# A change to a kernel

A Trainium2 kernel in Tile. Each change is traced through the code before it is run; then its result is given, and at the end why.

## The inputs

From the reference program:

~~~python
D_MODEL = 1024
BATCH = 1
SEQ = 1024
DEPTH = 1
DEC_BATCH = 1
DEC_SEQ = 1024
PAST_LEN = 128
GRID_W = 64
GLA_HEADS = 4
GLA_DK = 64
GLA_DV = 128
GLA_KEY = GLA_HEADS * GLA_DK
GLA_VAL = GLA_HEADS * GLA_DV
GLA_RANK = 16
GLA_TAU = 16.0
GLA_CHUNK = 64
POOL_GROUPS = 4
POOL_GC = 64
POOL_WIDTH = POOL_GROUPS * POOL_GC
POOL_WINDOWS = (2, 4, 8, 16)
NA_HEADS = 4
NA_HD = 64
NA_WIDTH = NA_HEADS * NA_HD
NA_WIN_R = 8
NA_WIN_C = 16
N_BRANCH = 3
D_FF = -(-8 * D_MODEL // (3 * 256)) * 256
DEEPNORM_ALPHA = (2 * DEPTH) ** 0.25
DEEPNORM_BETA = (8 * DEPTH) ** -0.25
LN_EPS = 1e-5
RMS_EPS = 1e-6
IN_SIZES = (GLA_KEY, GLA_KEY, GLA_VAL, GLA_VAL, 2 * GLA_RANK, POOL_WIDTH, 3 * NA_WIDTH, N_BRANCH * D_MODEL)
D_IN = sum(IN_SIZES)
IN_OFFSETS = [int(v) for v in np.cumsum(IN_SIZES)[:-1]]
kernel_name = 'hybrid_gla_pool_natten_encoder'
_first_inputs = setup_inputs
_narrow_inputs = setup_inputs
~~~

The reference program's inputs, by name, type and shape:

~~~text
x_prompt: float32 [1, 1024, 1024]
x_sample: float32 [1, 1024, 1024]
w_in: float32 [1, 1024, 5664]
gla_up_f: float32 [1, 16, 256]
gla_up_b: float32 [1, 16, 256]
gla_bias_f: float32 [1, 256]
gla_bias_b: float32 [1, 256]
gla_norm: float32 [1, 128]
pool_w: float32 [1, 4, 64, 64]
pool_scale: float32 [1, 256]
na_rpb: float32 [1, 4, 15, 31]
w_br_a: float32 [1, 512, 1024]
w_br_b: float32 [1, 256, 1024]
w_br_c: float32 [1, 256, 1024]
w_out: float32 [1, 1024, 1024]
ln1_g: float32 [1, 1024]
ln1_b: float32 [1, 1024]
w_gate: float32 [1, 1024, 2816]
w_up: float32 [1, 1024, 2816]
w_down: float32 [1, 2816, 1024]
ln2_g: float32 [1, 1024]
ln2_b: float32 [1, 1024]
~~~

## The kernel

This version passes the check below. Parts that the changes do not touch are left out, as marked.

~~~python
from collections import deque
import numpy as np
import concourse.bass as bass
import concourse.tile as tile
from concourse import mybir
F32 = mybir.dt.float32
F32R = mybir.dt.float32r
U32 = mybir.dt.uint32
AF = mybir.ActivationFunctionType
ALU = mybir.AluOpType
PSUM = bass.MemoryType.PSUM
DRAM = bass.MemoryType.DRAM
# ... lines 13 to 16 left out
NF = DFF // 128
# ... lines 18 to 22 left out
MM512 = 0.227
NPAGES = 94
NRAW = 7
NP = NF // 2
AHEAD = 0.5
PREP = 7.0
class Pair:
    def __init__(self, hi, lo):
        self.hi, self.lo = hi, lo
# ... lines 32 to 51 stand in the diff
        self.const, self.pgp, self.small, self.ps, self.dram = pools
        self.side = Side()
        self.order = []
        self.raws = []
        self.n_dma = 0
        self.n_prep = 0
        self.n_split = 0
        self.n_done = 0
# ... lines 60 to 65 stand in the diff
        return self.ps.tile([128, 512], F32, tag=tag, name="ps_" + tag)
    def tiny(self, shape, name, bufs=4):
        return self.small.tile(shape, F32, tag=name, name=name, bufs=bufs)
    def mm3(self, out, a, b, start, stop, **kw):
        mm = self.nc.tensor.matmul
        mm(out, a[0], b[0], start=start, stop=False, **kw)
        mm(out, a[0], b[1], start=False, stop=False, **kw)
        mm(out, a[1], b[0], start=False, stop=stop, **kw)
    def split_psum(self, ps, hi, lo):
        self.nc.scalar.copy(hi, ps)
        self.nc.vector.tensor_tensor(out=lo, in0=ps, in1=hi, op=ALU.subtract)
    def unit(self, src, shape):
        _, a, b = shape
        per = max(1, 512 // b)
        raws = []
        for a0 in range(0, a, per):
            n = min(per, a - a0)
            for b0 in range(0, b, 512):
                w = min(512, b - b0)
                if isinstance(src, list):
                    part = [(x[:, a0:a0 + n, :], c0, c) for x, c0, c in src]
                else:
# ... lines 88 to 114 stand in the diff
            return
        q, i = u["q"], u["i"]
        B = lambda k, j: q["blocks"][k, j]["raw"]
        tmp, a = q["tmp"], q["blocks"][1, 1]["n"]
        def comb(name, x, y):
            p = self.page("wt").rearrange("p (a b) -> p a b", a=a)
# ... lines 121 to 128 stand in the diff
            comb(4, B(2, 1), tmp[6])
        elif i != 5:
            tmp[i] = B(*{1: (1, 1), 2: (2, 1), 3: (2, 2)}[i])
    def split_unit(self, u):
# ... lines 133 to 143 stand in the diff
        if u["nb"] > 1:
            i = k * u["nb"] + c0 // 512
            j = 0
            c0 = c0 % 512
        else:
            i, j = k // u["per"], k % u["per"]
        return u["hi"][i][:, j, c0:c0 + n], u["lo"][i][:, j, c0:c0 + n]
    def chunk(self, us, fn, units=(), ahead=AHEAD):
        self.chunks.append(dict(us=us, fn=fn, units=list(units), ahead=ahead))
    def hook(self, fn):
        self.chunk(0.0, fn)
    def run(self):
        order = []
        t = 0.0
        seen = set()
        for c in self.chunks:
            c["t"] = t
            for u in c["units"]:
                if id(u) not in seen:
                    seen.add(id(u))
                    u["t"] = t - u.get("lead", 0.0)
                    order.append(u)
            t += c["us"]
        order.sort(key=lambda u: u["t"])
        self.order = order
        known = {}
        for u in order:
            for r in u["raws"]:
                if id(r) not in known:
                    known[id(r)] = len(self.raws)
                    r["users"] = 0
                    self.raws.append(r)
                r["users"] += 1
# ... lines 177 to 183 stand in the diff
        while self.n_split < len(order) and order[self.n_split]["t"] <= upto:
            u = order[self.n_split]
            self.advance_prep(self.n_split + 1)
            self.split_unit(u)
            self.n_split += 1
            for r in u["raws"]:
                r["users"] -= 1
# ... lines 191 to 200 stand in the diff
            if "q" in u:
                self.fetch(u["need"])
                self.prepare(u)
            elif self.n_prep == self.n_split:
                self.fetch(u["need"])
            else:
                break
            self.n_prep += 1
    def fetch(self, n):
        while self.n_dma < n:
            self.dma_raw(self.raws[self.n_dma])
            self.n_dma += 1
    def ct(self, shape, name, dt=F32):
        return self.const.tile(shape, dt, tag=name, name=name)
    def const_gla(self):
        nc, ins, ct, q = self.nc, self.ins, self.ct, self.nc.gpsimd
        self.up = ct([128, 4, 128], "up", F32R)
        raw = self.page("upr")
        raw3 = raw.rearrange("p (h c) -> p h c", h=4)
        nc.vector.memset(raw, 0.0)
        self.zb = ct([128, 4], "zb")
        for i, n in enumerate("fb"):
# ... lines 223 to 233 left out
        def fin():
            nc.scalar.copy(self.up, raw3)
            for p in (32, 96):
                sl = slice(p, p + 32)
                nc.vector.tensor_tensor(out=self.up[sl], in0=raw3[sl], in1=self.up[sl], op=ALU.subtract)
# ... lines 239 to 252 left out
    def const_misc(self):
# ... lines 254 to 257 left out
        for i, ws in enumerate(((2, 4), (8, 16))):
            for g, wd in enumerate(ws):
# ... lines 260 to 267 left out
    def const_na(self):
# ... lines 269 to 282 left out
        for i in range(3):
            t = ct([128, 2, 128], f"qb{i}", F32R)
            nc.gpsimd.memset(t.bitcast(F32), 0.0)
            self.qb.append(t)
# ... lines 287 to 298 left out
            def f():
                b = self.bank("s")
                g = self.G[pr][hf][:, j0:j0 + 7, :]
                nc.tensor.matmul(b[:, 0:280], mt[:, 128:256], g.rearrange("p j c -> p (j c)"), start=True, stop=True)
                nc.vector.tensor_copy(g, b[:, 0:280].rearrange("p (j c) -> p j c", j=7))
                bc = lambda x: x.rearrange("p (o c) -> p o c", o=1).to_broadcast([128, 7, 40])
                nc.vector.copy_predicated(g, bc(outm[:, 40 * hf:40 * hf + 40]), bc(mt[:, 0:40]))
# ... lines 306 to 315 left out
            def f():
                b = self.bank("s")
                for i in range(4):
                    src = st[4 * half + i, k // 4][:, (k % 4) * 128:(k % 4) * 128 + 128]
                    self.nc.tensor.transpose(b[:, i * 128:(i + 1) * 128], src, self.ident)
                hi, lo = self.page("xTh", F32R), self.page("xTl", F32R)
                self.split_psum(b, hi, lo)
                S.xT[k][half] = Pair(hi, lo)
# ... lines 324 to 331 left out
    def fm_product(self, b, u, xT, th, last=True):
        for k in range(NK):
            p = xT[k][th]
            self.mm3(b, self.w(u, k, 0, 128), (p.hi, p.lo), k == 0, k == NK - 1)
            if k == 3 or (last and k == 7):
                self.side.tick(12 * MM512)
    def fm_unit(self, S, c0, evac):
        u = self.unit(self.w_cols("w_in", c0, 128), [128, NK, 128])
        for th in range(2):
            def f(th=th):
                b = self.bank("m")
                self.fm_product(b, u, S.xT, th, False)
                evac(b, th)
                self.side.tick(12 * MM512)
            self.chunk(24 * MM512, f, [u])
    def tm_block(self, S, c0, evac):
        us = [self.unit(self.w_cols("w_in", c0, 256, 4 * i, 4), [128, 4, 256]) for i in range(2)]
        def part(tp):
            def f():
                b = self.bank("m")
                for t in (2 * tp, 2 * tp + 1):
                    o = b[:, (t % 2) * 256:(t % 2) * 256 + 256]
                    for k in range(NK):
                        self.mm3(o, self.xt(S, k, t), self.w(us[k // 4], k % 4, 0, 256), k == 0, k == NK - 1)
                    if t % 2 == 0:
                        self.side.tick(12 * MM512)
                evac(b, tp)
                self.side.tick(12 * MM512)
            return f
        for tp in range(4):
            self.chunk(24 * MM512, part(tp), us)
    def cv_lr(self, S, first):
        nc = self.nc
        S.lrT = [None, None]
        S.cv = self.dram.tile([T, 256], F32, tag="cv", name="cv")
        banks = {}
        ks = ((0, 3), (3, 3), (6, 2))
        for hf in range(2):
            if hf and first:
                self.hook(self.side.drain)
            for i, (k0, n) in enumerate(ks):
# ... lines 373 to 375 left out
                for j in range(2):
                    def f(i=i, j=j, k0=k0, n=n, u=u, hf=hf):
                        for t in (4 * hf + 2 * j, 4 * hf + 2 * j + 1):
                            if i == 0:
                                banks[t] = self.bank("m")
                            for kk in range(n):
                                k = k0 + kk
                                self.mm3(banks[t][:, 0:288], self.xt(S, k, t), self.w(u, kk, 0, 288), k == 0, k == NK - 1)
                            if i == 2:
                                self.cv_evac(S, banks.pop(t), t)
                        self.side.tick(2 * n * 3 * 0.123)
                    self.chunk(2 * n * 3 * 0.123, f, [u], 2.5)
    def cv_evac(self, S, b, t):
# ... lines 389 to 394 left out
        src = b[:, 256:288].rearrange("p (d r) -> p d r", d=2)
        nc.vector.tensor_copy(lr[:, :, 0:16], src)
        nc.vector.tensor_copy(lr[:, :, 32:48], src)
        nc.vector.tensor_tensor(out=lr[:, :, 16:32], in0=src, in1=lr[:, :, 0:16], op=ALU.subtract)
# ... lines 399 to 404 left out
        if t % 4 == 3:
# ... lines 406 to 419 left out
            S.lr_steps.append(step)
    def z_steps(self, S, h):
        nc = self.nc
        st = {}
        def z1():
            st["t"], st["a"] = [], []
            for th in range(2):
# ... lines 427 to 432 left out
                st["t"].append(t)
                st["a"].append(a)
# ... lines 435 to 440 left out
        def z4(th):
            def f():
                a, t = st["a"][th], st["t"][th]
                v = self.page("zv")
                st.setdefault("v", []).append(v)
                v4 = v.rearrange("p (j l) -> p j l", j=4)
                nc.gpsimd.memset(v4[:, :, 63:64], 0.0)
                for j in range(4):
                    o = j * 128
                    nc.vector.tensor_tensor_scan(out=v[:, o + 64:o + 128], data0=a[:, o + 64:o + 128],
                                                 data1=t[:, o + 64:o + 128], initial=0.0, op0=ALU.add, op1=ALU.subtract)
                    r = slice(o + 63, o if o else 0, -1)
                    nc.vector.tensor_tensor_scan(out=self.rev(v, o, o + 63), data0=self.rev(t, o + 1, o + 64),
                                                 data1=self.rev(a, o + 1, o + 64), initial=0.0, op0=ALU.add, op1=ALU.subtract)
            return f
        def z5():
            c = self.tiny([128, 8], "zc")
            e = self.tiny([128, 8], "ze")
            for th in range(2):
                a, t, v = (x[th].rearrange("p (j l) -> p j l", j=4) for x in (st["a"], st["t"], st["v"]))
                cs = c[:, 4 * th:4 * th + 4].rearrange("p (j l) -> p j l", l=1)
                nc.vector.tensor_tensor(out=cs, in0=a[:, :, 0:1], in1=t[:, :, 0:1], op=ALU.subtract)
                nc.vector.tensor_tensor(out=cs, in0=cs, in1=v[:, :, 0:1], op=ALU.subtract)
# ... lines 464 to 471 left out
            for v in st["v"]:
# ... lines 473 to 475 left out
                S.ek[h].append(ek)
                S.eq[h].append(v)
# ... lines 478 to 484 left out
    def qk_evac(self, S, pr, which):
        nc = self.nc
        def f(b, th):
            for i in range(2):
                h = 2 * pr + i
                d = S.q if which == "q" else S.k
                e = (S.eq if which == "q" else S.ek)[h][th]
                o = self.page(which + "s")
                d[h].append(o)
                for z in range(2):
                    src = b[64 * i:64 * i + 64, :]
                    sl = slice(64 * z, 64 * z + 64)
                    if which == "q":
                        nc.vector.scalar_tensor_tensor(out=o[sl], in0=src, scalar=0.125, in1=e[sl], op0=ALU.mult, op1=ALU.mult)
                    else:
                        nc.vector.tensor_tensor(out=o[sl], in0=src, in1=e[sl], op=ALU.mult)
            if th == 1:
                for i in range(2):
                    (S.eq if which == "q" else S.ek).pop(2 * pr + i)
        return f
    def v_evac(self, S, pr):
        def f(b, tp):
            p = self.page("v")
            self.nc.scalar.copy(p, b)
            S.v[pr].append(p)
        return f
    def og_evac(self, S, pr):
        nc = self.nc
        def f(b, tp):
            t = self.page("ogt")
            nc.scalar.activation(t, b, AF.Tanh, scale=0.5)
            nc.vector.scalar_tensor_tensor(out=t, in0=t, scalar=1.0, in1=b, op0=ALU.add, op1=ALU.mult)
            t4 = t.rearrange("p (i c) -> p i c", c=128)
            g = self.gn.rearrange("p (o c) -> p o c", o=1).to_broadcast([128, 4, 128])
            nc.gpsimd.tensor_tensor(out=t4, in0=t4, in1=g, op=ALU.mult)
            S.og[pr].append(t)
        return f
    def gla_steps(self, S, h):
# ... lines 523 to 528 left out
        def g1(b_):
            def f():
                b = self.bank("s")
                for j in range(4 * b_, 4 * b_ + 4):
                    nc.tensor.transpose(b[:, (j % 4) * 128:(j % 4) * 128 + 128], blk(S.k[h], j), self.ident)
                p = self.page("kt")
                nc.scalar.copy(p, b)
                st.setdefault("kt", []).append(p)
            return f
        def g2(b_):
            def f():
# ... lines 540 to 549 left out
                for j in range(4 * b_, 4 * b_ + 4):
# ... lines 551 to 553 left out
                    elif j == 7:
# ... lines 555 to 570 left out
            def f():
                bf = self.bank("s")
                bb = self.bank("s")
                for j in range(4 * b_, 4 * b_ + 4):
                    sl = slice((j % 4) * 128, (j % 4) * 128 + 128)
                    nc.tensor.matmul(bb[:, sl], blk(S.k[h], j)[64:128], blk(S.q[h], j)[64:128], start=True, stop=True)
                    nc.tensor.matmul(bf[:, sl], blk(S.k[h], j)[0:64], blk(S.q[h], j)[0:64], start=True, stop=True)
                a = self.page("at")
                v3 = lambda x: x.rearrange("p (j l) -> p j l", j=4)
                bc = lambda x: x.rearrange("p (o l) -> p o l", o=1).to_broadcast([128, 4, 128])
                nc.vector.tensor_tensor(out=v3(a), in0=v3(bb), in1=bc(self.w2), op=ALU.mult)
                nc.vector.copy_predicated(v3(a), bc(self.lt), v3(bf))
                st[("a", b_)] = a
            return f
        def g5(b_):
            def f():
                b = self.bank("s")
                a = st.pop(("a", b_))
                for j in range(4 * b_, 4 * b_ + 4):
                    sl = slice((j % 4) * 128, (j % 4) * 128 + 128)
                    nc.tensor.matmul(b[:, sl], a[:, sl], vv(j), start=True, stop=False)
                    nc.tensor.matmul(b[:, sl], blk(S.q[h], j), blk(st["s"], j), start=False, stop=True)
                ss = self.tiny([128, 4], "ss")
                y = self.page("y")
                for i in range(4):
                    sl = slice(i * 128, i * 128 + 128)
                    nc.scalar.activation(y[:, sl], b[:, sl], AF.Square, accum_out=ss[:, i:i + 1])
                nc.gpsimd.tensor_scalar(out=ss, in0=ss, scalar1=1.0 / 128, scalar2=RMS_EPS, op0=ALU.mult, op1=ALU.add)
                nc.gpsimd.tensor_tensor(out=ss, in0=ss, in1=self.mhalf[:, 0:4], op=ALU.pow)
                st[("o", b_)] = (b, ss, y)
            return f
        def g6(b_):
            def f():
                b, ss, y = st.pop(("o", b_))
                for i in range(4):
                    sl = slice(i * 128, i * 128 + 128)
                    nc.vector.scalar_tensor_tensor(out=y[:, sl], in0=b[:, sl], scalar=ss[:, i:i + 1], in1=og(4 * b_ + i),
                                                   op0=ALU.mult, op1=ALU.mult)
                S.ya_tok[h].append(y)
                if b_ == 1:
                    st.clear()
                    S.q[h] = S.k[h] = None
                    if hi_ == 1:
                        S.v[pr] = S.og[pr] = None
            return f
        return [g1(0), g1(1), g2(0), g2(1), g4(0), g3, g4(1), g5(0), g5(1), g6(0), g6(1)]
    def gla_y_steps(self, S):
        nc = self.nc
        S.ya = [[None, None] for _ in range(4)]
        steps = []
        for h in range(4):
            for th in range(2):
                def f(h=h, th=th):
                    b = self.bank("s")
                    y = S.ya_tok[h][th]
                    for i in range(4):
                        sl = slice(i * 128, i * 128 + 128)
                        nc.tensor.transpose(b[:, sl], y[:, sl], self.ident)
                    S.ya_tok[h][th] = None
                    hi, lo = self.page("yah", F32R), self.page("yal", F32R)
                    self.split_psum(b, hi, lo)
                    S.ya[h][th] = Pair(hi, lo)
                steps.append(f)
        return steps
    def pin_evac(self, S, i):
        nc = self.nc
        def f(b, th):
            if th == 0:
                S.pseg[i] = [self.page("pseg") for _ in range(4)]
                nc.gpsimd.memset(S.pseg[i][0][:, 0:8], 0.0)
                nc.gpsimd.memset(S.pseg[i][3][:, 264:272], 0.0)
            t0 = 512 * th
            for g in range(4):
                lo, hi = max(256 * g - 8, t0), min(256 * g + 264, t0 + 512)
                if lo < hi:
                    c = lo - (256 * g - 8)
                    nc.scalar.copy(S.pseg[i][g][:, c:c + hi - lo], b[:, lo - t0:hi - t0])
        return f
    def pool_steps(self, S):
        nc = self.nc
        steps = []
        S.yb = [[None, None] for _ in range(2)]
        L = 272
        dm = {}
        for i in range(2):
            for g in range(4):
                def f(i=i, g=g):
# ... lines 658 to 675 left out
                    for s, t in src:
                        nc.vector.scalar_tensor_tensor(out=d[s, o:o + 256], in0=t[s, 8:264], scalar=self.rw[s, i:i + 1],
                                                       in1=p[s, 8:264], op0=ALU.mult, op1=ALU.subtract)
                        for edge, c, r in ((0, 8, 0), (3, 256, 8)):
                            if g == edge:
                                e = d[s, o + c - 8:o + c]
                                nc.vector.tensor_tensor(out=e, in0=t[s, c:c + 8], in1=self.rc[s, i, r:r + 8], op=ALU.mult)
                                nc.vector.tensor_tensor(out=e, in0=e, in1=p[s, c:c + 8], op=ALU.subtract)
                steps.append(f)
            for th in range(2):
                def f2(i=i, th=th):
                    b = self.bank("s")
                    nc.tensor.matmul(b, self.pw[:, i, :], dm.pop((i, th)), start=True, stop=True)
# ... lines 689 to 691 left out
                    nc.vector.scalar_tensor_tensor(out=lo, in0=b, scalar=sc, in1=hi, op0=ALU.mult, op1=ALU.subtract)
                    S.yb[i][th] = Pair(hi, lo)
                steps.append(f2)
        return steps
    def cq_evac(self, S, pr):
        def f(b, th):
            p = self.page("cq")
            self.nc.scalar.activation(p, b, AF.Copy, scale=-0.125)
            S.cq[pr].append(p)
        return f
    def ck_evac(self, S, pr):
        def f(b, th):
            hi, lo = self.page("ckh", F32R), self.page("ckl", F32R)
            self.split_psum(b, hi, lo)
            S.ck[pr].append(Pair(hi, lo))
        return f
    def cv_halves(self, S):
        nc = self.nc
        S.cvh = []
        for hf in range(2):
# ... lines 712 to 714 left out
            S.cvh.append(d.rearrange("r (c f) -> (r c) f", f=256))
    def na_steps(self, S, pr):
        nc = self.nc
        st = {}
        S.yc[pr] = [None, None]
# ... lines 720 to 722 left out
        def load():
            slot, pages = 0, []
            st["v"] = {}
            for hf in range(2):
                for starts in ((0, 3, 6, 9), (12,), (2, 5, 8, 11), (4, 7, 10), (14,)):
                    n, keys = len(starts), 120 if starts[0] < 14 else 80
                    done = 0
                    while done < n:
                        if slot % 4 == 0:
                            pages.append(self.page("nv"))
# ... lines 733 to 742 left out
        def prep(g):
# ... lines 744 to 747 left out
            for i in range(2):
# ... lines 749 to 754 left out
                nc.gpsimd.tensor_tensor(out=lo, in0=x, in1=hi, op=ALU.subtract)
        def score(g):
            rp, hf = g // 2, g % 2
            qb = st.pop(("qb", g))
# ... lines 759 to 781 left out
        def transp(g):
            s = st.pop(("p", g))
            last = 120 if rows[g // 2] == 9 else 80
            b = self.bank("s")
            for i, n in enumerate((120, 120, last)):
                nc.tensor.transpose(b[0:n, i * 128:i * 128 + 128], s[:, i * 120:i * 120 + n], self.ident)
            p = self.page("pt")
            if last == 120:
# ... lines 790 to 794 left out
        def pv(g):
            rp, hf = g // 2, g % 2
            p = st.pop(("pt", g))
# ... lines 798 to 800 left out
            last = 120 if rows[rp] == 9 else 80
            for i, n in enumerate((120, 120, last)):
# ... lines 803 to 818 left out
            def f():
                if g < 16:
                    score(g)
                    if g + 2 < 16:
                        prep(g + 2)
                if 0 <= g - 2 < 16:
                    transp(g - 2)
                if 0 <= g - 3 < 16:
                    pv(g - 3)
            return f
        return load, [lambda: (prep(0), prep(1))] + [step(g) for g in range(19)]
    def gate_branch(self, S, br, wname, nk, get_y, first, last):
# ... lines 831 to 833 left out
        for f_ in range(NK):
# ... lines 835 to 837 left out
            for th in range(2):
                def f(f_=f_, th=th, ub=ub, ug=ug):
# ... lines 840 to 843 left out
                    self.side.tick(12 * MM512)
# ... lines 845 to 850 left out
                    self.side.tick(3 * nk * MM512)
# ... lines 852 to 856 left out
                    if last:
                        hi, lo = self.page("mh", F32R), self.page("ml", F32R)
                        nc.scalar.activation(hi, m, AF.Copy, scale=0.5)
                        nc.vector.scalar_tensor_tensor(out=lo, in0=m, scalar=0.5, in1=hi, op0=ALU.mult, op1=ALU.subtract)
# ... lines 861 to 866 left out
                self.chunk((24 + 3 * nk) * MM512, f, [ub, ug])
    def wout(self, S, s):
        nc = self.nc
        S.acc = [[None, None] for _ in range(8)]
        S.x1f = {}
        S.xop = {i: [None] * 4 for i in range(1, 8)}
        S.x1e = self.dram.tile([T, D], F32, tag="x1e", name="x1e")
        self.hook(lambda: self.ln_bcast([S], "ln1"))
        def norm(t):
            mv = S.mv.pop(t)
# ... lines 877 to 880 left out
        for ch in range(2):
            us = []
            for i in range(4):
                src = self.ins["w_out"][0, i * 256:(i + 1) * 256, ch * 512:(ch + 1) * 512].rearrange("(k p) c -> p k c", p=128)
                us.append(self.unit(src, [128, 2, 512]))
                us[-1]["lead"] = (0.5 if ch else 0.1) * (3 - i) * 24 * MM512
            for t in range(8):
                def f(ch=ch, t=t, us=us):
# ... lines 889 to 894 left out
                    S.acc[t].append(a)
                    sl = slice(tt * 128, tt * 128 + 128)
                    for k in range(NK):
                        mp = S.m[k][th]
                        self.mm3(b, (mp.hi[:, sl], mp.lo[:, sl]), self.w(us[k // 2], k % 2, 0, 512), k == 0, k == NK - 1)
                        if k % 2 == 1:
                            self.side.tick(6 * MM512)
# ... lines 902 to 907 left out
                    if ch == 1 and t == 4:
                        self.side.attach([lambda k=k: self.x1_first(S, k) for k in range(NK)], 19.0)
                    if ch == 1 and t == 7:
                        self.side.drain()
                        S.late = [lambda: norm(7), lambda: spill(6), lambda: spill(7)]
                self.chunk(24 * MM512, f, us, 2.0)
    def ln_affine(self, S, t, mv, hs):
        nc = self.nc
        for h in hs:
            p = S.acc[t][h]
            nc.vector.scalar_tensor_tensor(out=p, in0=p, scalar=mv[:, 0:1], in1=S.ln[0][h], op0=ALU.subtract, op1=ALU.mult)
# ... lines 919 to 921 left out
    def ln_bcast(self, Ss, name):
        ln = []
        for S in Ss:
            S.ln = ln
        for v in ("_g", "_b"):
            pgs = []
            for h in range(2):
                p = self.page("lnb")
                self.nc.gpsimd.dma_start(out=p, in_=self.ins[name + v][0:1, h * 512:(h + 1) * 512].to_broadcast([128, 512]))
                pgs.append(p)
            ln.append(pgs)
    def ln_stats(self, S, t, h):
# ... lines 934 to 940 left out
        nc.vector.bn_aggr(out=mv[:, 0:2], in_=S.bst.pop(t))
        nc.gpsimd.tensor_scalar(out=mv[:, 2:3], in0=mv[:, 1:2], scalar1=LN_EPS, scalar2=None, op0=ALU.add)
        nc.gpsimd.tensor_tensor(out=mv[:, 2:3], in0=mv[:, 2:3], in1=self.mhalf[:, 0:1], op=ALU.pow)
        S.mv[t] = mv
# ... lines 945 to 948 left out
            src = S.acc[4 * th + i][k // 4][:, (k % 4) * 128:(k % 4) * 128 + 128]
            nc.tensor.transpose(b[:, i * 128:i * 128 + 128], src, self.ident)
        x = self.page("x1f")
        nc.scalar.copy(x, b)
        S.x1f[k, th] = x
        return x
# ... lines 955 to 961 stand in the diff
    def x1_second(self, S):
        f, tmp = S.x1f, {}
        def comb(e, x, y, op):
            p = self.page("x1s")
            e.tensor_tensor(out=p, in0=x, in1=y, op=op)
            return p
        def s2(k):
            def g():
                a21, a22 = self.x1_page(S, k, 1), self.x1_page(S, k + 4, 1)
                tmp[1, k] = comb(self.nc.vector, a21, a22, ALU.add)
# ... lines 972 to 978 stand in the diff
            def g():
                self.x1_operand(S, 7, k, comb(self.nc.vector, f.pop((k, 0)), f.pop((k, 1)), ALU.subtract))
            return g
# ... lines 982 to 997 stand in the diff
        out = self.group_order(0)
        for q in range(4, n - 4):
            for x in [(q, i) for i in (1, 2, 6, 5, 7)] + [(q + 1, 1), (q, 4), (q, 3)]:
                if x not in out:
                    out.append(x)
        return out + [x for x in self.group_order(n - 4) if x not in out]
    def product_order(self, n):
        out = []
        def emit(*x):
            if x not in out and x[0] < n:
                out.append(x)
# ... lines 1009 to 1019 left out
    def strassen_banks(self, Q, i, tag="m"):
        name = {1: "X", 6: "X", 7: "X", 4: "X", 2: "Z", 5: "W", 3: "W"}[i]
        start = i in (1, 2, 5)
        if start:
            Q[name] = self.bank(tag)
        return Q[name], start
    def copy_out(self, b, name):
# ... lines 1027 to 1039 stand in the diff
        def out(Q, c, src):
            if Q["gate"]:
                p = src if src is not Q.get("X") else self.page("si")
                nc.scalar.activation(p, src, AF.Silu)
                si[Q["p"], c] = p
            else:
                p = si[Q["p"], c]
# ... lines 1047 to 1050 left out
        def product(n, Q, i):
            def f():
                b, start = self.strassen_banks(Q, i, "m" if i == 1 or n0 <= n < n1 else "s")
                wh, wl = Q["ops"][i]["op"]
                for k in range(4):
                    self.mm3(b, (wh[:, k, :], wl[:, k, :]), S.xop[i][k], start and k == 0, k == 3, skip_group_check=True)
                    if k == 1:
                        self.side.tick(6 * MM512)
                Q["ops"][i].pop("op")
                if i == 1:
                    Q["s1"] = self.copy_out(b, "s1")
                elif i == 2:
                    out(Q, 11, add(Q.pop("s1"), Q.pop("Z")))
                elif i == 6:
                    Q["u2"] = self.copy_out(b, "u2")
                elif i == 7:
                    Q["u3"] = self.copy_out(b, "u3")
                elif i == 4:
                    out(Q, 21, Q["X"])
                    Q.pop("X")
                elif i == 3:
                    out(Q, 12, add(Q.pop("u2"), Q.pop("W")))
                if "u3" in Q and "W" in Q:
# ... lines 1074 to 1080 stand in the diff
            return f
        def stage(i):
            def f():
# ... lines 1084 to 1096 stand in the diff
            if (n, i) == (n1, 5):
                self.hook(lambda: at_end(5))
            self.chunk(12 * MM512, product(n, qs[n], i), [qs[n]["ops"][i]], 5.0)
    def a_steps(self, S, p, a):
        nc = self.nc
        tmp = {}
        def comb(x, y, op):
# ... lines 1104 to 1110 stand in the diff
                elif i == 2:
                    src = a[12]
                elif i == 6:
                    tmp[1] = comb(a[21], a[22], ALU.add)
                    src = tmp[2] = comb(tmp[1], a[11], ALU.subtract)
                elif i == 5:
                    src = tmp.pop(1)
                elif i == 7:
                    src = comb(a.pop(11), a.pop(21), ALU.subtract)
                elif i == 4:
# ... lines 1121 to 1127 stand in the diff
                o = 2 * self.USE.index(i)
# ... lines 1129 to 1136 stand in the diff
            w = self.ins["w_down"][0]
# ... lines 1138 to 1144 stand in the diff
            ops = [self.quartet_units(row(p)) for p in part]
# ... lines 1146 to 1152 stand in the diff
                                   end=s == len(Ss) - 1 and t == 3))
# ... lines 1154 to 1160 stand in the diff
                for t, h in Q["res"][g:g + 1]:
                    p = S.res[t, h] = self.page("res")
                    nc.sync.dma_start(out=p, in_=S.x1e[t * 128:(t + 1) * 128, h * 512:(h + 1) * 512])
                n = 4 if g < 3 else 2
                for j, p in enumerate(Q["part"]):
                    pg = self.page("a", F32R)[:, 0:n * 128].rearrange("p (o c) -> p o c", o=n)
                    nc.sync.dma_start(out=pg.bitcast(F32), in_=S.ad[p][:, Q["t"], 4 * g:4 * g + n, :])
                    Q["a"][j][g] = pg
            return f
        def late(f=None):
            if pend:
                pend.popleft()()
            if f is not None:
                pend.append(f)
        pend = deque()
        def add(Q, t, h, b, e=None):
            S = Q["S"]
            a = S.acc[t][h]
            if a is None:
                S.acc[t][h] = b
                return
            if a is not b:
                (e or nc.vector).tensor_tensor(out=a, in0=a, in1=b, op=ALU.add)
            if (t, h) in S.res and e is None:
                nc.vector.scalar_tensor_tensor(out=a, in0=S.res.pop((t, h)), scalar=ALPHA, in1=a, op0=ALU.mult, op1=ALU.add)
        def product(Q, i):
            def f():
                n = len(Q["part"])
                b, start = self.strassen_banks(Q, i)
                o = 2 * self.USE.index(i)
                for j in range(n):
                    pg = Q["a"][j][o // 4]
                    self.mm3(b, (pg[:, o % 4, :], pg[:, o % 4 + 1, :]), [x[:, 0, :] for x in Q["ops"][j][i]["op"]],
                             start and j == 0, j == n - 1, skip_group_check=True)
                t = Q["t"]
                e = nc.vector if Q["last"] and Q["end"] else nc.gpsimd
# ... lines 1197 to 1202 left out
                elif i == 2:
                    add(Q, t, 0, Q.pop("Z"))
                    if "s1" in Q:
                        add(Q, t, 0, Q.pop("s1"), nc.vector)
                elif i == 6:
# ... lines 1208 to 1212 left out
                elif i == 5 and not Q["first"]:
                    add(Q, t + 4, 1, Q["W"])
                elif i == 7:
# ... lines 1216 to 1219 left out
                    else:
                        late(lambda: add(Q, t + 4, 1, u3, e))
                elif i == 4:
                    late()
                    if Q["first"]:
                        add(Q, t + 4, 0, self.copy_out(Q.pop("X"), "x"))
                    else:
                        add(Q, t + 4, 0, Q.pop("X"))
                    if Q["last"]:
                        self.finish(Q, t + 4)
                elif i == 3:
                    late()
                    add(Q, t, 1, Q.pop("W"))
                    if "u2" in Q:
                        add(Q, t, 1, Q.pop("u2"), e)
                    if Q["last"]:
                        self.finish(Q, t)
                self.side.tick(3 * n * MM512)
            return f
        order = self.product_order(len(qs))
        loads, at, now = [], [], 0.0
        for n, i in order:
            o = self.USE.index(i)
            if (n, o // 2) not in loads:
                loads.append((n, o // 2))
                at.append(now)
            now += 3 * len(qs[n]["part"]) * MM512
        k, now = 0, 0.0
        while at[k] <= 9.0:
            self.pre.append(load(qs[loads[k][0]], loads[k][1]))
            k += 1
        for n, i in order:
            Q = qs[n]
            while k < len(loads) and at[k] <= now + 9.0:
                self.hook(load(qs[loads[k][0]], loads[k][1]))
                k += 1
            if Q["last"] and i == 1 and Q["t"] == 0 and Q["s"] == 0:
                self.hook(lambda: self.ln_bcast(Ss, "ln2"))
            self.chunk(3 * len(Q["part"]) * MM512, product(Q, i), [o[i] for o in Q["ops"]], 2.0)
            now += 3 * len(Q["part"]) * MM512
    def finish(self, Q, t):
        S, s = Q["S"], Q["s"]
# ... lines 1262 to 1269 left out
        if Q["end"]:
            self.side.drain()
# ... lines 1272 to 1274 left out
        elif t > 3:
            self.held = steps, out
        else:
            a = self.held
            nop = lambda: None
            self.side.attach([a[0][0], steps[0]] + (self.outs or [nop] * 4) + [a[0][1], steps[1]], 40 * MM512)
            self.outs = a[1] + out
    def ln_affine_pre(self, S, t, halves):
        for h in halves:
            p = S.acc[t][h]
            self.nc.vector.scalar_tensor_tensor(out=p, in0=p, scalar=S.mv[t][:, 0:1], in1=S.ln[0][h],
                                                op0=ALU.subtract, op1=ALU.mult)
    def ln2_norm(self, S, s, t, halves):
        nc, mv = self.nc, S.mv.pop(t)
# ... lines 1289 to 1298 left out
    def build(self):
        Ss = [State() for _ in self.xs]
        for s, S in enumerate(Ss):
# ... lines 1302 to 1304 left out
        self.side.drain()
    def start(self, S):
# ... lines 1307 to 1311 left out
        self.fetch(2)
        self.xload(0, 0, st, (1,))
        self.fetch(4)
        self.xload(0, 1, st)
        self.fetch(NRAW)
# ... lines 1317 to 1322 left out
        gate = self.tiny([128, 1], "gate", 1)
        nc.gpsimd.tensor_copy(gate, st[7, 1][:, 0:1])
        self.early = self.const_gla()
        self.more = self.const_na() + self.const_gla2()
        self.side.attach(self.xt_steps(S, 1, st), 11.0)
    def sequence(self, Ss, s):
        S, n, side, hook = Ss[s], len(self.xs), self.side, self.hook
        first, last = s == 0, s == n - 1
        if first:
            hook(lambda: self.start(S))
        self.cv_lr(S, first)
        nas = {}
        def after_cv():
            side.drain()
            steps = [f for z in zip(self.z_steps(S, 0), self.z_steps(S, 1)) for f in z]
            steps = [lambda: None] * 2 + steps
            if first:
                steps = self.early + steps + self.more
            side.attach(S.lr_steps + steps, 19.0)
        hook(after_cv)
# ... lines 1343 to 1346 left out
        hook(lambda: (self.cv_halves(S), load_na(0)))
        self.fm_unit(S, O_CQ, self.cq_evac(S, 0))
        def na0():
            side.drain()
            side.attach(nas[0], 52.0)
        hook(na0)
# ... lines 1353 to 1355 left out
        hook(lambda: load_na(1))
        self.fm_unit(S, O_CQ + 128, self.cq_evac(S, 1))
        def na1():
            side.drain()
            if first:
                self.const_misc()
            side.attach(nas[1], 52.0)
        hook(na1)
# ... lines 1364 to 1367 left out
        def gla(pr):
            a, b = self.gla_steps(S, 2 * pr), self.gla_steps(S, 2 * pr + 1)
            off, out = 5, []
            for i in range(len(a) + off):
                out += a[i:i + 1]
                if i >= off:
                    out.append(b[i - off])
            return out
        def g0():
            side.drain()
            side.attach(gla(0) + self.pool_steps(S) + [f for z in zip(self.z_steps(S, 2), self.z_steps(S, 3)) for f in z], 100.0)
        hook(g0)
        self.gate_branch(S, 2, "w_br_c", 2, lambda: S.yc, True, False)
        hook(side.drain)
# ... lines 1382 to 1385 left out
        hook(lambda: side.attach(gla(1) + self.gla_y_steps(S), 98.0))
        self.gate_branch(S, 1, "w_br_b", 2, lambda: S.yb, False, False)
        hook(side.drain)
# ... lines 1389 to 1391 left out
        def at_end(i):
            if last:
# ... lines 1394 to 1398 left out
                self.xload(s + 1, 0, st)
            elif i == 2:
                side.drain()
                side.attach(self.xt_steps(Ss[s + 1], 0, st), 90 * MM512)
            elif i == 3:
                self.xload(s + 1, 1, st)
# ... lines 1405 to 1412 stand in the diff
                side.q.popleft()()
        hook(whole)
class State:
    def __init__(self):
        self.xT = [[None, None] for _ in range(NK)]
        self.lr_steps = []
        self.c2, self.eq, self.ek = {}, {}, {}
        self.q = [[] for _ in range(4)]
        self.k = [[] for _ in range(4)]
        self.v = [[], []]
        self.og = [[], []]
        self.ya_tok = [[] for _ in range(4)]
# ... lines 1425 to 1428 left out
        self.m = [[None, None] for _ in range(NK)]
# ... lines 1430 to 1436 left out
def shape_constants():
# ... lines 1438 to 1448 left out
    for g, w in enumerate((2, 4, 8, 16)):
# ... lines 1450 to 1454 left out
_W = ["w_in", "gla_up_f", "gla_up_b", "gla_bias_f", "gla_bias_b", "gla_norm", "pool_w", "pool_scale", "na_rpb",
      "w_br_a", "w_br_b", "w_br_c", "w_out", "ln1_g", "ln1_b", "w_gate", "w_up", "w_down", "ln2_g", "ln2_b"]
def kernel(**inputs):
# ... lines 1458 to 1465 left out
    for name, a in given.items():
        arrays[f"in_{name}"] = a
        aps[name] = nc.dram_tensor(f"in_{name}", a.shape, _mybir.dt.from_np(a.dtype), kind="ExternalInput").ap()
# ... lines 1469 to 1473 left out
~~~

## The check

Each version is built for the chip and then run in the instruction-level simulator with its race detector on. The run must end, and the outputs must be finite and agree with the reference within bounds. A version can fail by a data race, a semaphore race, a deadlock, NaN or inf, wrong values, a read of memory that it has not written, or a refusal by the build. The simulator fills memory that was never written with NaN and refuses most reads of bytes that still belong to an earlier tile. Tile gives a tile its slot at its first write; tiles of one tag take their slots in the order in which the code first writes them, while other ready work may be reordered; a deadlock over slots is found when the kernel is built.

## Change 1, to the kernel above

~~~diff
--- before.py
+++ after.py
@@ -32,20 +32,28 @@
 class Side:
     def __init__(self):
         self.q = deque()
+        self.after = deque()
         self.credit = 0.0
         self.rate = 0.0
+    def flush(self):
+        while self.after:
+            self.after.popleft()[1]()
     def attach(self, steps, over_us):
         self.q.extend(steps)
         self.rate = len(self.q) / max(over_us, 1e-6)
         self.credit = 0.0
     def tick(self, us):
+        self.flush()
         self.credit += us * self.rate
         while self.credit >= 1.0 and self.q:
             self.credit -= 1.0
+            self.flush()
             self.q.popleft()()
     def drain(self):
+        self.flush()
         while self.q:
             self.q.popleft()()
+            self.flush()
 class Kernel:
     def __init__(self, tc, ins, xs, ys, pools):
         self.tc, self.nc, self.ins, self.xs, self.ys = tc, tc.nc, ins, xs, ys
@@ -60,6 +68,7 @@
         self.chunks = []
         self.pre = []
         self.outs = []
+        self.nraw = NRAW
     def page(self, name, dt=F32):
         return self.pgp.tile([128, 512], dt, tag="pg", name=name)
     def bank(self, tag="m"):
@@ -88,27 +97,28 @@
                     part = [(src[:, a0:a0 + n, b0:b0 + w], 0, w)]
                 raws.append(dict(src=part, n=n, w=w))
         return dict(raws=raws, per=per, nb=(b + 511) // 512)
-    def quartet_units(self, src):
+    def quartet_units(self, src, early=0.0):
         blocks = {}
         for k, j in ((1, 1), (2, 1), (1, 2), (2, 2)):
             ap = src(k, j)
             n, w = ap.shape[1], ap.shape[2]
             blocks[k, j] = dict(src=[(ap, 0, w)], n=n, w=w)
         q = dict(blocks=blocks, tmp={})
-        use = {1: ((1, 1),), 2: ((2, 1),), 6: ((1, 1), (1, 2), (2, 2)), 5: (), 7: ((1, 2), (2, 2)), 4: ((2, 1),), 3: ((2, 2),)}
-        return {i: dict(raws=[blocks[x] for x in use[i]], q=q, i=i) for i in use}
+        use = {1: ((1, 1),), 2: ((2, 1),), 6: ((1, 1), (1, 2), (2, 2)), 5: ((1, 1), (1, 2)) if early else (),
+               7: ((1, 2), (2, 2)), 4: ((2, 1),), 3: ((2, 2),)}
+        return {i: dict(raws=[blocks[x] for x in use[i]], q=q, i=i, early=early if i in (4, 5, 6, 7) else 0.0) for i in use}
     def dma_raw(self, r):
         raw = self.page("raw")[:, 0:r["n"] * r["w"]].rearrange("p (a b) -> p a b", a=r["n"])
         for src, c0, n in r["src"]:
             self.nc.sync.dma_start(out=raw[:, :, c0:c0 + n], in_=src)
         r["raw"] = raw
-    def split(self, src, shape=None):
+    def split(self, src, shape=None, of=None):
         hi, lo = self.page("wh", F32R), self.page("wl", F32R)
         if shape is not None:
             n = shape * src.shape[2]
             hi, lo = (x[:, 0:n].rearrange("p (a b) -> p a b", a=shape) for x in (hi, lo))
         self.nc.scalar.copy(hi, src)
-        self.nc.vector.tensor_tensor(out=lo, in0=src, in1=hi, op=ALU.subtract)
+        self.side.after.append((of, lambda: self.nc.vector.tensor_tensor(out=lo, in0=src, in1=hi, op=ALU.subtract)))
         return hi, lo
     def prepare(self, u):
         if "q" not in u:
@@ -121,8 +131,10 @@
             self.nc.gpsimd.tensor_tensor(out=p, in0=x, in1=y, op=ALU.subtract)
             tmp[name] = p
             return p
+        if i in (5, 6) and 5 not in tmp:
+            comb(5, B(1, 2), B(1, 1))
         if i == 6:
-            comb(6, B(2, 2), comb(5, B(1, 2), B(1, 1)))
+            comb(6, B(2, 2), tmp[5])
         elif i == 7:
             comb(7, B(2, 2), B(1, 2))
         elif i == 4:
@@ -133,11 +145,11 @@
         if "q" in u:
             q = u["q"]
             src = q["tmp"][u["i"]]
-            u["op"] = self.split(src, q["blocks"][1, 1]["n"])
+            u["op"] = self.split(src, q["blocks"][1, 1]["n"], u)
             return
         u["hi"], u["lo"] = [], []
         for r in u["raws"]:
-            hi, lo = self.split(r.pop("raw"), r["n"])
+            hi, lo = self.split(r.pop("raw"), r["n"], u)
             u["hi"].append(hi)
             u["lo"].append(lo)
     def w(self, u, k, c0, n):
@@ -177,7 +189,10 @@
             u["need"] = 1 + max([known[id(r)] for r in u["raws"]], default=-1)
         for c in self.chunks:
             if c["us"]:
+                self.side.flush()
                 self.advance(c["t"] + c["us"] + c["ahead"])
+                if any(u is x for u, _ in self.side.after for x in c["units"]):
+                    self.side.flush()
             c["fn"]()
     def advance(self, upto):
         order = self.order
@@ -191,10 +206,10 @@
             while self.n_done < self.n_dma and not self.raws[self.n_done]["users"]:
                 self.n_done += 1
         n = self.n_split
-        while n < len(order) and order[n]["t"] <= upto + PREP:
+        while n < len(order) and order[n]["t"] - order[n].get("early", 0.0) <= upto + PREP:
             n += 1
         self.advance_prep(n)
-        self.fetch(min(len(self.raws), self.n_done + NRAW))
+        self.fetch(min(len(self.raws), self.n_done + self.nraw))
     def advance_prep(self, n):
         while self.n_prep < n:
             u = self.order[self.n_prep]
@@ -955,7 +970,7 @@
     def x1_operand(self, S, i, k, src):
         hi, lo = self.page("x1h", F32R), self.page("x1l", F32R)
         self.nc.scalar.copy(hi, src)
-        self.nc.vector.tensor_tensor(out=lo, in0=src, in1=hi, op=ALU.subtract)
+        self.side.after.append((None, lambda: self.nc.vector.tensor_tensor(out=lo, in0=src, in1=hi, op=ALU.subtract)))
         S.xop[i][k] = (hi, lo)
     def x1_first(self, S, k):
         self.x1_operand(S, 1 + k // 4, k % 4, self.x1_page(S, k, 0))
@@ -972,7 +987,7 @@
             return g
         def s2b(k):
             def g():
-                tmp[2, k] = comb(self.nc.vector, tmp[1, k], f[k, 0], ALU.subtract)
+                tmp[2, k] = comb(self.nc.vector, tmp.pop((1, k)), f[k, 0], ALU.subtract)
                 self.x1_operand(S, 6, k, tmp[2, k])
             return g
         def o7(k):
@@ -982,16 +997,18 @@
         def o4(k):
             return lambda: self.x1_operand(S, 4, k, f.pop((k + 4, 1)))
         def o5(k):
-            return lambda: self.x1_operand(S, 5, k, tmp.pop((1, k)))
+            return lambda: self.x1_operand(S, 5, k, tmp[1, k])
         def o3(k):
             def g():
                 self.x1_operand(S, 3, k, comb(self.nc.vector, f.pop((k + 4, 0)), tmp.pop((2, k)), ALU.subtract))
             return g
         r = range(4)
-        return [[g(k) for g in gs for k in r] for gs in ((s2,), (s2b,), (o7,), (o4, o5), (o3,), ())]
+        return [[g(k) for g in gs for k in r] for gs in ((s2, o5), (s2b,), (o7,), (o4,), (o3,))]
     USE = (1, 2, 6, 5, 7, 4, 3)
     def group_order(self, q0):
         qs = range(q0, q0 + 4)
+        if q0 == 0:
+            return [(q, i) for i in (1, 2, 5, 6, 7, 4, 3) for q in qs]
         out = [(q, i) for i in (1, 2, 6, 7, 4) for q in qs]
         return out + [(q0, 5), (q0 + 1, 5), (q0, 3), (q0 + 2, 5), (q0 + 1, 3), (q0 + 3, 5), (q0 + 2, 3), (q0 + 3, 3)]
     def grouped_order(self, n):
@@ -1027,13 +1044,13 @@
         p = self.page(name)
         self.nc.scalar.copy(p, b)
         return p
-    def gate_up(self, S, x1_stages, at_end):
+    def gate_up(self, S, x1_stages, at_end, end_us):
         nc = self.nc
         qs = []
         for p in range(NP):
             for n in ("w_gate", "w_up"):
                 src = lambda k, j: self.w_cols(n, (2 * p + j - 1) * 128, 128, 4 * k - 4, 4)
-                qs.append(dict(p=p, gate=n == "w_gate", ops=self.quartet_units(src)))
+                qs.append(dict(p=p, gate=n == "w_gate", ops=self.quartet_units(src, 14.0 if p < 2 else 0.0)))
         S.ad = [self.dram.tile([128, 4, 14, 128], F32, tag=f"a{p}", name=f"a{p}") for p in range(NP)]
         si = {}
         n0, n1 = 4, 2 * NP - 4
@@ -1074,7 +1091,8 @@
                     out(Q, 22, add(Q.pop("u3"), Q["W"]))
                 if i == 3 and not Q["gate"]:
                     p = Q["p"]
-                    self.side.attach(self.a_steps(S, p, {c: si.pop((p, c)) for c in (11, 12, 21, 22)}), 30.0)
+                    over = 55.0 if p < 2 else 30.0 if p < NP - 2 else end_us
+                    self.side.attach(self.a_steps(S, p, {c: si.pop((p, c)) for c in (11, 12, 21, 22)}), over)
                 self.side.tick(6 * MM512)
                 if n == 2 * NP - 1:
                     S.xop[i] = None
@@ -1084,13 +1102,13 @@
                 self.side.drain()
                 if i == 0:
                     nop = lambda: None
-                    self.side.attach([S.late.pop(0)] + [nop] * 6 + x1_stages[0] + [nop] + x1_stages[1], 88 * MM512)
-                elif i > 1:
-                    self.side.attach(x1_stages[i] + S.late, 46 * MM512)
+                    self.side.attach([S.late.pop(0)] + [nop] * 6 + x1_stages[0] + [nop], 92 * MM512)
+                elif i < 6:
+                    self.side.attach(x1_stages[i - 1] + S.late, 46 * MM512)
                     S.late = []
             return f
         for j, (n, i) in enumerate(self.grouped_order(2 * NP)):
-            if j < 24 and j % 4 == 0 and j != 4:
+            if j < 28 and j % 4 == 0 and j != 4:
                 self.hook(stage(j // 4))
             if n >= n1 and i != 5 and i != 3 and (n, i) == (n1 if i != 1 else n1 + 1, i):
                 self.hook(lambda j=(1, 2, 6, 7, 4).index(i): at_end(j))
@@ -1104,7 +1122,7 @@
             t = self.page("as")
             nc.vector.tensor_tensor(out=t, in0=x, in1=y, op=op)
             return t
-        def operand(i):
+        def sums(i):
             def f():
                 if i == 1:
                     src = a[11]
@@ -1121,7 +1139,11 @@
                     src = a.pop(22)
                 else:
                     src = comb(a.pop(12), tmp.pop(2), ALU.subtract)
-                tmp["o", i] = self.split(src)
+                tmp["s", i] = src
+            return f
+        def split(i):
+            def f():
+                tmp["o", i] = self.split(tmp.pop(("s", i)))
             return f
         def store(i):
             def f():
@@ -1129,8 +1151,12 @@
                 for j, x in enumerate(tmp.pop(("o", i))):
                     nc.sync.dma_start(out=S.ad[p][:, :, o + j, :], in_=x.bitcast(F32).rearrange("p (t c) -> p t c", t=4))
             return f
-        nop = lambda: None
-        return [g for z in zip([operand(i) for i in self.USE] + [nop], [nop] + [store(i) for i in self.USE]) for g in z]
+        rounds = [[] for _ in range(10)]
+        for j, i in enumerate(self.USE):
+            rounds[j].append(sums(i))
+            rounds[j + 1].insert(0, split(i))
+            rounds[j + 3].append(store(i))
+        return [f for r in rounds for f in r]
     def down(self, Ss):
         nc = self.nc
         def row(p):
@@ -1138,7 +1164,7 @@
             return lambda k, j: w[(2 * p + k - 1) * 128:(2 * p + k) * 128, (j - 1) * 512:j * 512].rearrange("p (o c) -> p o c", o=1)
         for S in Ss:
             S.res = {}
-        parts = [[0, 1], [2, 3], [4], [5, 6], [7, 8], [9, 10]]
+        parts = [[0, 1], [2, 3], [4, 5], [6, 7], [8, 9, 10]]
         qs = []
         before = 24 * MM512
         for part in parts:
@@ -1146,7 +1172,7 @@
             for j, i in enumerate(self.USE):
                 for o in ops:
                     o[i]["lead"] = before * (7 - j) / 7
-            before = MM512 * 84
+            before = MM512 * 60
             for s in range(len(Ss)):
                 for t in range(4):
                     qs.append(dict(S=Ss[s], s=s, part=part, t=t, ops=ops, first=part is parts[0], last=part is parts[-1],
@@ -1154,7 +1180,7 @@
         for Q in qs:
             Q["a"] = [[None] * 4 for _ in Q["part"]]
             t, c = Q["t"], parts.index(Q["part"])
-            Q["res"] = {1: [(t, 0), (t + 4, 1)], 3: [(t + 4, 0), (t, 1)]}.get(c, [])
+            Q["res"] = {1: [(t, 0), (t + 4, 1)], 2: [(t + 4, 0), (t, 1)]}.get(c, [])
         def load(Q, g):
             def f():
                 S = Q["S"]
@@ -1405,8 +1431,9 @@
             elif i == 4:
                 side.drain()
                 side.attach(self.xt_steps(Ss[s + 1], 1, st), 90 * MM512)
-        self.gate_up(S, self.x1_second(S), at_end)
+        self.gate_up(S, self.x1_second(S), at_end, 60.0 if last else 24.0)
         if last:
+            hook(lambda: setattr(self, "nraw", 4))
             hook(lambda: [S.__setattr__("acc", [[None, None] for _ in range(8)]) for S in Ss])
         def whole():
             while not last and Ss[s + 1].xT[NK - 1][1] is None:
~~~

### Trace

1. Hunks in order.
   - `Side`: new `after` queue with `flush`, called in `tick` and `drain`.
   - `Kernel`: `self.nraw`.
   - `quartet_units`: an `early` value, and raws (1,1),(1,2) for unit 5 when early.
   - `split`: the `lo` subtract is deferred (tag "pg").
   - `prepare`: sum 5 may be built by unit 5 or by unit 6.
   - `split_unit`: passes `u`.
   - `run`: flushes. `advance`: early preparation and `nraw`.
   - `x1_operand`: deferred `lo`. `x1_second`: stages regrouped.
   - `group_order(0)`: order 1,2,5,6,7,4,3 (PSUM X, Z, W).
   - `gate_up`: stages and rates. `a_steps`: rounds (DRAM `ad`).
   - `down`: new parts, leads and `res` index. `sequence`: `end_us` and a hook for `nraw`.

2. Can a matmul read a weight `lo` before its deferred write is issued? A chunk runs `self.advance(...)`, then flushes if any pending entry's `u` is in `c["units"]`, then calls `c["fn"]()`. A unit has `t` no greater than the chunk's, so it is already split, and its pending write is either flushed earlier or matched here. The printed products read only units listed in their own chunk (`us`, `[u]`, `[ub, ug]`, `[qs[n]["ops"][i]]`, `[o[i] for o in Q["ops"]]`). The lambda's `hi`, `lo`, `src` are fresh locals of each `split` call, so no late binding occurs. Although `r.pop("raw")` drops the name, the lambda still holds the source. This closes.

3. Is `x1_operand`'s `lo`, queued with `None`, written before its product? Any step popped in `tick` or `drain` is followed by a flush at the next step, at the end of the drain iteration, or by `self.side.flush()` at the next chunk with `us`. Products are such chunks. Closed.

4. Does `store(i)` see `lo`? For j=0, `sums` lands in round 0, `split` at the front of round 1, `store` in round 3. A middle round such as 4 reads [split(3), store(1), sums(4)]. The last store is in round 9, and ten rounds exist. At least one further step separates split from store, so a flush intervenes under `tick` and `drain`. `whole` pops without a flush, but the steps it needs there are `xt_steps`, attached ahead of the last `a_steps`, and they use the immediate `split_psum`. Sources also hold: `a[11]` and `a[21]` are read by 6 before 7 pops them, and `tmp[1]` is read by 6 before 5 pops it.

5. Are the x1 operands ready under the new order? Group 0 positions are: 1 at j=0-3, 2 at 4-7, 5 at 8-11, 6 at 12-15, 7 at 16-19, 4 at 20-23, 3 at 24-27. Hooks fall at j=0, 8, 12, 16, 20, 24.
   - j=0 attaches `s2`, `o5`; j=8 drains them before product 5.
   - j=8 attaches `x1_stages[1]`, s2b; drained at 12 before product 6.
   - Then o7, o4, o3 are drained at 16, 20, 24.
   `o5` reads `tmp[1, k]` in stage 0, before s2b pops it. `f[k,0]` is read by s2b before o7 pops it. `S.late` is attached at i=2. All consistent.

6. Does the early product 5 break the Winograd sums? W then holds P5 alone at product 7, where `u3` appears and `add(Q.pop("u3"), Q["W"])` forms block 22. Product 3 later accumulates into W with start False, and `W` is popped for block 12. That gives the same terms as before, when block 22 was formed at 5. Gate precedes up for each i because `q` rises inside each i, so `si` exists.

7. PSUM: do four W banks fit? For n<4, X goes to "m" and the rest to "s". Four X fill four "m" banks. Each Z is popped at its own product 2, so all are gone by j=8. Four W are then in "s". `self.ps.tile` gives no per-tag bufs, so both tags share one count; four X already need four, and 8 banks allow four each. Is another "s" bank wanted from j=8 to 24? The printed transposing helper `x1_page` is called only from `s2`, drained at j=8; s2b, o7, o4, o3 use pages only, and the printed parts of `a_steps` use no bank. W of q=0 is freed at j=24. Queries n≥4 use "m", whose X banks free at product 4. The pool's construction line is left out, but this count is consistent.

8. Prepared units: unit 5 of q 0-3 now comes first in `order`, and it lists (1,1),(1,2), so `fetch(u["need"])` brings both before `comb(5, ...)`. Unit 6 then reads `tmp[5]`. For p≥2, 6 precedes 5 in the order, so 5 with no raws finds its sum.

9. Pages: could more than 94 be live and deadlock? A product takes 2.72 us. At j=8, splits reach j+2 and early preparations about j+10.
   - xop for 1,2,5: 24 pages; x1f: 16; tmp: 4; remaining acc: 4.
   - weight raws: up to 16; sums: about 11; hi/lo: about 6; outputs: at most 4.
   That is about 85. By j=12 sums 5 and most (1,1) and (1,2) raws are gone, while s2b adds 8, leaving it near 80. Tight, with part of the accounting hidden, but under 94.

10. `down`: NF=22, NP=11, and the parts cover 0 to 10 once. In the last part, weights are 3×7×2=42 pages, acc 16 for one sequence, `a` about 11, ln 4, copies about 4: about 77. While splitting, with five of seven unit kinds done (30 pages), raws and sums add roughly 20, about 85; `nraw` at 4 limits prefetch. Previous weights (28 pages) drain before the new ones peak. For one sequence this closes; the second sequence's 16 acc pages tighten it.

11. `res`: indices 1 and 2 cover (t,0),(t+4,1) and (t+4,0),(t,1), loaded at g=0 and g=1. Their adds are at i=2 (g 0), i=5 (g 1), i=4 and i=3, never before the load. Each residual enters once.

12. Is `S.ad[10]` stored before its load is issued? Its steps are attached at the end of gate_up over 60 us. The load belongs to the fifth part, after four parts of 2×168×0.227≈76 us each, about 305 us.

13. Forecast: the riskiest new access is a product's read of a deferred `lo`. The match-and-flush in `run` closes it for weights, and the chunk-start flush for x1. The residual danger is a slot deadlock on the 94 pages, which the estimates for one sequence do not reach. No wrong term or unwritten read was found, so a pass is expected.

Verdict before the run: it passes the check (chance of passing: 75 in 100).

### Result

The version passed the check.

## Why change 1 passed

A near version read memory that it had not written, or went out of bounds:

~~~text
RuntimeError: Attempt to read data for sbuf tensor wl_10660 (id: 1667) accessed memory that's potentially conflicting with
  - wl_10571 (line 72, 
~~~

From that version to this one:

~~~diff
--- before.py
+++ after.py
@@ -48,4 +48,5 @@
         while self.credit >= 1.0 and self.q:
             self.credit -= 1.0
+            self.flush()
             self.q.popleft()()
     def drain(self):
@@ -53,5 +54,5 @@
         while self.q:
             self.q.popleft()()
-        self.flush()
+            self.flush()
 class Kernel:
     def __init__(self, tc, ins, xs, ys, pools):
~~~

The place most easily broken is `store(i)` in `a_steps`. It sends both pages of `tmp.pop(("o", i))` to `S.ad`, and the `lo` page is written only by the subtract that `split` puts on `self.side.after`. With j the place of i in `USE`, `split(i)` stands in round j+1 and `store(i)` in round j+3, so other steps lie between, but a step runs the deferred subtract only if a flush is called.

This version calls `self.flush()` before each pop in `tick` and after each step in `drain`. Under these two loops every `lo` is therefore written before the step that stores it.

The near version flushed only outside the two loops: at the top of `tick`, and before and after the loop of `drain`. A loop that popped `split(i)` and `store(i)` together then issued the store with the `lo` subtract still pending. The tile `wl_10660` had no write ahead of its read, and the read met bytes of `wl_10571`. The name `wl` is the one `split` gives to `lo`.

The message does not name the reader. The match in `run` covers the matmuls, which leaves the store. That it ran in `drain` is likely, because even at the shortest distance a `tick` would have to pop `split(3)`, `store(7)`, `store(4)` and `store(3)` together, and in `gate_up` the printed rates give about one or two pops a tick. The deciding rule is the check's own: most reads of bytes that still belong to an earlier tile are refused, and this one was. Which drain met it is not run.

On a chip. No chip run of this version is shown, and a pass in the simulator leaves that open.

The trace in hindsight. Step 4 decided it: "so a flush intervenes under `tick` and `drain`" is the property the near version lacked. Step 7 is false in "is called only from `s2`": `x1_first` also calls `x1_page`, though those steps are drained in `wout` at `ch == 1 and t == 7`, so no bank is wanted later. Its "Queries n≥4 use "m"" holds only for 4 ≤ n < 18, since `n1` is 2 * 11 - 4: from n = 18 only product 1 takes "m", and products 2 and 5 take "s", in the last group, whose order the change leaves as it was. The totals of 85 and 77 add up. Steps 7, 9 and 10 rest on an unprinted pool line or on estimated pages, and step 4's remark on `whole` rests partly on left-out lines. The pass settles the page deadlock and the bank count.

To carry over. When a write is put on a queue to be issued later, list every reader that is itself a queued step, here a DMA store, and check that each loop popping several steps flushes the write between producer and reader.
